# A change to a kernel

A Trainium2 kernel in Tile. Each change is traced through the code before it is run; then its result is given, and at the end why.

## The inputs

From the reference program:

~~~python
D_MODEL = 1024
BATCH = 1
SEQ = 1024
DEPTH = 1
DEC_BATCH = 8
DEC_SEQ = 1
PAST_LEN = 256
PAGE_SIZE = 128
HEAD_DIM = 64
HPG = 4
GROUPS = ((128, 1), (512, 4), (2048, 16))
N_HEADS = len(GROUPS) * HPG
ATTN_W = N_HEADS * HEAD_DIM
ATTN_OUT_W = HPG * HEAD_DIM
D_CONV = D_MODEL
CONV_K = 31
D_FF = int(math.ceil(8 * D_MODEL / 3 / 256)) * 256
D_PLE = 256
N_BUCKETS = 32
MAX_DIST = 2048
BLK = 128
EPS = 1e-6
NEG = -1e30
SCALE = HEAD_DIM ** -0.5
IN_SPLITS = (ATTN_W, 2 * ATTN_W, 3 * ATTN_W, 3 * ATTN_W + 2 * D_CONV)
IN_W = 3 * ATTN_W + 2 * D_CONV + 2 * D_MODEL
kernel_name = 'hybrid_dilated_attn_conformer_conv_decoder_step'
_drawn_inputs = setup_inputs
def setup_inputs(seed: int = 0) -> dict:
    key = jax.random.key(seed)
    ks = jax.random.split(key, 32)
    f32 = jnp.float32
    def nrm(k, shape, scale):
        return scale * jax.random.normal(k, shape, f32)
    def gain(k, shape):
        return 1.0 + 0.05 * jax.random.normal(k, shape, f32)
    cl = [min(w, PAST_LEN) for (w, _) in GROUPS]
    return {
        'x_prompt': nrm(ks[0], (BATCH, SEQ, D_MODEL), 1.0),
        'x_sample': nrm(ks[1], (DEC_BATCH, DEC_SEQ, D_MODEL), 1.0),
        'p_prompt': nrm(ks[2], (DEPTH, BATCH, SEQ, D_PLE), 1.0),
        'p_sample': nrm(ks[3], (DEPTH, DEC_BATCH, DEC_SEQ, D_PLE), 1.0),
        'cache_kv_w128': nrm(ks[4], (DEPTH, DEC_BATCH, cl[0], 2, HPG, HEAD_DIM), 1.0),
        'cache_kv_w512': nrm(ks[5], (DEPTH, DEC_BATCH, cl[1], 2, HPG, HEAD_DIM), 1.0),
        'cache_kv_w2048': nrm(ks[6], (DEPTH, DEC_BATCH, cl[2], 2, HPG, HEAD_DIM), 1.0),
        'state_conv': nrm(ks[7], (DEPTH, DEC_BATCH, CONV_K - 1, D_CONV), 0.5),
        'rel_bias': nrm(ks[8], (N_BUCKETS, N_HEADS), 0.5),
        'norm_mix_pre': gain(ks[9], (DEPTH, D_MODEL)),
        'w_in': nrm(ks[10], (DEPTH, D_MODEL, IN_W), D_MODEL ** -0.5),
        'conv_w': nrm(ks[11], (DEPTH, CONV_K, D_CONV), CONV_K ** -0.5),
        'conv_b': nrm(ks[12], (DEPTH, D_CONV), 0.02),
        'conv_ln_g': gain(ks[13], (DEPTH, D_CONV)),
        'conv_ln_b': nrm(ks[14], (DEPTH, D_CONV), 0.02),
        'w_conv_out': nrm(ks[15], (DEPTH, D_CONV, D_MODEL), D_CONV ** -0.5),
        'w_attn_out': nrm(ks[16], (DEPTH, ATTN_OUT_W, D_MODEL), ATTN_OUT_W ** -0.5),
        'w_out': nrm(ks[17], (DEPTH, D_MODEL, D_MODEL), D_MODEL ** -0.5),
        'norm_mix_post': gain(ks[18], (DEPTH, D_MODEL)),
        'norm_ffn_pre': gain(ks[19], (DEPTH, D_MODEL)),
        'w_ffn_in': nrm(ks[20], (DEPTH, D_MODEL, 2 * D_FF), D_MODEL ** -0.5),
        'w_ffn_out': nrm(ks[21], (DEPTH, D_FF, D_MODEL), D_FF ** -0.5),
        'norm_ffn_post': gain(ks[22], (DEPTH, D_MODEL)),
        'ple_norm': gain(ks[23], (DEPTH, D_MODEL)),
        'w_ple_gate': nrm(ks[24], (DEPTH, D_MODEL, D_MODEL), D_MODEL ** -0.5),
        'w_ple_proj': nrm(ks[25], (DEPTH, D_PLE, D_MODEL), D_PLE ** -0.5),
    }
def setup_inputs(seed=0):
    import zlib
    import numpy as np
    out = dict(_drawn_inputs(seed))
    spreads = {}
    factors = {'conv_ln_b': 3.47, 'ple_norm': 23.245}
    for name, (base, spread) in spreads.items():
        noise = np.random.default_rng([zlib.crc32(name.encode()), seed]).standard_normal(out[name].shape)
        drawn = base * np.exp(spread * noise) if base else spread * noise
        out[name] = jnp.asarray(drawn.astype(out[name].dtype))
    for name, factor in factors.items():
        out[name] = (out[name] * factor).astype(out[name].dtype)
    return out
~~~

## The kernel

This version passes the check below. Parts that the changes do not touch are left out, as marked.

~~~python
from collections import deque
from contextlib import ExitStack
import numpy as np
import concourse.bass as bass
import concourse.tile as tile
from concourse import mybir
from concourse._compat import with_exitstack
from concourse.masks import make_identity
F32 = mybir.dt.float32
F32R = mybir.dt.float32r
AF = mybir.ActivationFunctionType
ALU = mybir.AluOpType
AX = mybir.AxisListType
P = 128
S = 1024
NS = 8
T = S + NS
D = 1024
KT = D // P
DFF = 2816
# ... lines 21 to 25 left out
SLOT = 1032
NSLOT = 43
NRAW = 3
BUD = 2.95
RATE = 0.74
DONE = 0
CYCLES = [x for i in range(6) for x in (("t", i), ("u", i + 2))]
QC = ((0, 258), (258, 258), (516, 258), (774, 258))
LC = ((0, 344), (344, 344), (688, 344))
QN = 258
NH = DFF // P
CLASSIC = 3
# ... lines 38 to 53 stand in the diff
    PSUM = bass.MemoryType.PSUM
    def pool(name, bufs, space=None):
        if space is None:
            return ctx.enter_context(tc.tile_pool(name=name, bufs=bufs))
        return ctx.enter_context(tc.tile_pool(name=name, bufs=bufs, space=space))
    const = pool("const", 1)
    actp = pool("actp", NSLOT)
    rawp = pool("rawp", NRAW)
    scp = pool("scp", 4)
    rlp = pool("rlp", 6)
    colp = pool("colp", 4)
    dram = pool("dram", 1, bass.MemoryType.DRAM)
    psg = pool("psg", 3, PSUM)
    psa = pool("psa", 1, PSUM)
    uid = [0]
    def nm(s):
        uid[0] += 1
        return f"{s}_{uid[0]}"
    def act(s, dt=F32):
        return actp.tile([P, SLOT], dt, tag="act", name=nm(s))
    def sc(s, shape=(P, 512)):
        return scp.tile(list(shape), F32, tag="sc", name=nm(s))
    def rl(s):
        return rlp.tile([P, CW], F32, tag="rl", name=nm(s))
    gtags = deque(["g"])
    def bank():
        gtags.rotate(-1)
        t = gtags[-1]
        return (psg if t == "g" else psa).tile([P, 512], F32, tag=t, name=nm("g"))
# ... lines 83 to 87 left out
        return psa.tile([P, 512], F32, tag=mtags[-1], name=nm("m"))
# ... lines 89 to 98 left out
    V, A, G, SY = (Engine(e) for e in (nc.vector, nc.scalar, nc.gpsimd, nc.sync))
    TE = nc.tensor
    caches = [ins["cache_kv_w128"][0], ins["cache_kv_w512"][0], ins["cache_kv_w2048"][0]]
    state = ins["state_conv"]
    xT_in, pT_in = ins["xT"], ins["pT"]
    w_in, w_conv_out, w_out = ins["w_in"], ins["w_conv_out"], ins["w_out"]
    w_ffn_in, w_ple_gate = ins["w_ffn_in"], ins["w_ple_gate"]
    w_attn_out, w_ffn_out, w_ple_proj = ins["w_attn_out"], ins["w_ffn_out"], ins["w_ple_proj"]
    yT, kTo, vTo = outs["yT"], outs["kT"], outs["vT"]
    kvs = outs["kvs"]
    cvp, cvs = outs["cvp"], outs["cvs"]
    def scratch(name, shape):
        return dram.tile(list(shape), F32, name=name)
    d_gA = scratch("d_gA", (KT, P, T))
    d_gB = scratch("d_gB", (KT, P, T))
# ... lines 114 to 119 stand in the diff
    d_row = scratch("d_row", (4, SLOT))
    d_bias = scratch("d_bias", (P, 4, SLOT))
    d_sbias = [scratch(f"d_sbias{g}", (NS, n, 4)) for g, n in enumerate((128, 64, 16))]
    d_qkv = scratch("d_qkv", (3, NS, 16, 768))
    ident = const.tile([P, P], F32, name="ident")
    make_identity(nc, ident)
    onesD = const.tile([P, 1], F32, name="onesD")
    V.memset(onesD, 1.0 / D)
    mhalf = const.tile([P, 4], F32, name="mhalf")
    V.memset(mhalf, -0.5)
    mhalf2 = const.tile([P, 4], F32, name="mhalf2")
    ysp = const.tile([P, KT, NS], F32, name="ysp")
# ... lines 132 to 140 left out
    def w_cols(w, c0, nk=KT):
        wq.append((w[c0 // P], nk))
        return len(wq) - 1
    def w_rows(w, k):
        wq.append((w[k * P:(k + 1) * P, :].rearrange("p (f m) -> p f m", m=P), 8))
        return len(wq) - 1
    def w_pair(w, ks, half):
        srcs = [w[k * P:(k + 1) * P, :].rearrange("p (b h c) -> p b h c", b=2, h=2)[:, :, half] for k in ks]
        wq.append((srcs, None))
        return len(wq) - 1
    raws = {}
    def load_weight():
        j = w_emitted[0]
        src, n = wq[j]
        r = rawp.tile([P, 8 * P], F32, tag="raw", name=nm("raw"))
        if n is None:
            for i, x in enumerate(src):
# ... lines 158 to 162 left out
    def fetch(j):
# ... lines 164 to 167 left out
        return raws.pop(j)
    def ensure(i):
        i = min(i, len(wq) - 1)
        while w_emitted[1] <= i:
            while w_emitted[0] < min(w_emitted[1] + NRAW, len(wq)):
                load_weight()
            j = w_emitted[1]
            r, n = raws.pop(j), wq[j][1]
            hi, lo = act("wh", F32R), act("wl", F32R)
            A.activation(hi[:, :n * P], r[:, :n * P], AF.Copy)
            V.tensor_sub(lo[:, :n * P], r[:, :n * P], hi[:, :n * P].bitcast(F32))
            wt[j] = tuple(x[:, :n * P].rearrange("p (k m) -> p k m", m=P) for x in (hi, lo))
            w_emitted[1] += 1
    def W(i):
        return wt[i]
    bg = deque()
    credit = [0]
    def pump(us):
        credit[0] += us
        while credit[0] > 0 and bg:
            try:
                credit[0] -= next(bg[0]) or 1.0
            except StopIteration:
                bg.popleft()
# ... lines 192 to 194 left out
    def tick(us):
        if chains:
            ch = chains[0]
            ch[1] += us * RATE
            while ch[1] > 0:
                try:
                    v = next(ch[0])
                except StopIteration:
                    chains.popleft()
                    break
                ch[1] -= v
                if v >= WAITS and len(chains) > 1:
                    beside(chains[1], v)
    def beside(ch, us):
        while us > 0:
            try:
                v = next(ch[0])
# ... lines 212 to 217 left out
    def finish(key):
        while any(ch[2] == key for ch in chains):
            tick(5)
# ... lines 221 to 224 left out
    def mm3(ps, n, hi_w, lo_w, xh, xl, first, last, more=False):
        TE.matmul(ps, hi_w, xh, start=first, stop=False, skip_group_check=more)
        TE.matmul(ps, hi_w, xl, start=False, stop=False, skip_group_check=more)
        TE.matmul(ps, lo_w, xh, start=False, stop=last, skip_group_check=more)
    def gemm_bank(wi, xs, c, nk=KT, mid=None, at=MID):
        t0, n = rng(c)
        ps = bank()
        sp = W(wi)
        for k in range(nk):
            if k == at and mid is not None:
                mid()
            if k == MID and mids:
                mids.popleft()()
            xh, xl = xs[k]
            mm3(ps[:, :n], n, sp[0][:, k], sp[1][:, k],
                xh[:, t0:t0 + n], xl[:, t0:t0 + n], k == 0, k == nk - 1)
        while later:
            later.popleft()()
        return ps
    def gemm_bank_rows(wis, f, xs, c):
        t0, n = rng(c)
        ps = bank()
        nk = len(wis)
        for k in range(nk):
            xh, xl = xs[k]
            sp = W(wis[k])
            mm3(ps[:, :n], n, sp[0][:, f], sp[1][:, f],
                xh[:, t0:t0 + n], xl[:, t0:t0 + n], k == 0, k == nk - 1)
        return ps
    def split_to(src, hi, lo, c):
        t0, n = rng(c)
        A.activation(hi[:, t0:t0 + n], src, AF.Copy)
# ... lines 257 to 260 left out
    def token_rstd(acc, c):
        ps = misc()
# ... lines 263 to 265 left out
        V.tensor_reduce(cs, ps[:, :3 * P].rearrange("p (b f) -> p b f", f=P), axis=AX.X, op=ALU.add)
        r0 = colp.tile([P, 3], F32, tag="col", name=nm("r0"))
        V.tensor_scalar(r0, cs, 1.0 / D, EPS, op0=ALU.mult, op1=ALU.add)
# ... lines 269 to 271 left out
    def bcast_cols(r1, c):
        rb = misc()
        for b, o in tok_blocks(c):
            TE.transpose(rb[:, o:o + P], r1[:, b:b + 1].to_broadcast([P, P]), ident)
        return rb
    class SumSq:
        def __init__(self, c, parts=1):
            self.n, self.acc = rng(c)[1], [None] * parts
        def add(self, f, src):
            n, e = self.n, f % len(self.acc)
            if self.acc[e] is None:
                self.acc[e] = rl("acc")
                A.activation(self.acc[e][:, :n], src, AF.Square)
                return
            sq = rl("sq")
            A.activation(sq[:, :n], src, AF.Square)
            V.tensor_add(self.acc[e][:, :n], self.acc[e][:, :n], sq[:, :n])
# ... lines 289 to 293 left out
    def split_alt(src, hi, lo, c, f):
        t0, n = rng(c)
        A.activation(hi[:, t0:t0 + n], src, AF.Copy)
        V.tensor_sub(lo[:, t0:t0 + n], src, hi[:, t0:t0 + n].bitcast(F32))
    def split_scaled(src, g, hi, lo, c):
        t0, n = rng(c)
# ... lines 300 to 302 left out
    def chunk_slots(name):
        sl = [act(name) for _ in range(4)]
        return sl, [sl[f // 2][:, f % 2 * CW:(f % 2 + 1) * CW] for f in range(KT)]
    def load_chunk(sl, src, c, i0=0):
        t0, n = rng(c)
        for i, s in enumerate(sl[i0:], i0):
# ... lines 309 to 313 left out
    for i in range(2):
        wi_gate[i] = w_cols(w_in, U0 + D + i * P)
        wi_a[i] = w_cols(w_in, U0 + i * P)
    for kind, i in CYCLES:
        if kind == "u":
            wi_gate[i] = w_cols(w_in, U0 + D + i * P)
            wi_a[i] = w_cols(w_in, U0 + i * P)
        else:
            g, hp = triples[i]
            for j in range(3):
                wi_qkv[i, j] = w_cols(w_in, j * 768 + g * 256 + hp * P)
    wi_gB = [w_cols(w_in, U0 + 3 * D + i * P) for i in range(KT)]
    wi_gA = [w_cols(w_in, U0 + 2 * D + i * P) for i in range(KT)]
    wi_A = [w_rows(w_attn_out, k) for k in range(2)]
    wi_C = [w_cols(w_conv_out, i * P) for i in range(KT)]
    wi_O = [w_cols(w_out, i * P) for i in range(KT)]
    wi_cl = [(w_cols(w_ffn_in, j * P), w_cols(w_ffn_in, DFF + j * P)) for j in range(CLASSIC)]
    wi_st = {}
# ... lines 332 to 338 stand in the diff
        for half in range(2):
            for i in range(g, g + PER):
# ... lines 341 to 349 stand in the diff
    def load_x(c):
        xin[c] = chunk_slots("xin")
        load_chunk(xin[c][0], xT_in, c)
    hs = [(act("hh", F32R), act("hl", F32R)) for _ in range(KT)]
    rbx = [rl("rb0"), rl("rb1")]
    def load_raw(n):
        while w_emitted[0] < n:
            load_weight()
    def norm_sums(c):
        sq = SumSq(c, 2)
        for f in range(KT):
            sq.add(f, xin[c][1][f][:, :CH[c][1]])
        return sq.total()
    def norm_factor(r1, c):
        rb = bcast_cols(r1, c)
        A.activation(rbx[c], rb[:, :CW], AF.Copy)
    def norm_apply(c, fs, rb):
        t0, n = CH[c]
        last = None
        for f in list(fs) + [None]:
            if f is not None:
                hf = rl("hf")
                V.scalar_tensor_tensor(hf[:, :n], xin[c][1][f][:, :n], vec(V_MIXPRE, f), rb[:, :n],
                                       op0=ALU.mult, op1=ALU.mult)
                A.activation(hs[f][0][:, t0:t0 + n], hf[:, :n], AF.Copy)
            if last is not None:
                h, g = last
                V.tensor_sub(hs[g][1][:, t0:t0 + n], h[:, :n], hs[g][0][:, t0:t0 + n].bitcast(F32))
            last = (hf, f)
    def norm_plain(c, f):
        split_scaled(xin[c][1][f], vec(V_MIXPRE, f), hs[f][0], hs[f][1], c)
    def setup():
        nonlocal mtags
        mtags = deque(ALLM)
        strow = [act("strow") for _ in range(2)]
        for i in range(2):
            SY.dma_start(strow[i][:120, :D], state[i * 4:(i + 1) * 4].rearrange("b t c -> (b t) c"))
        for cp in range(4):
# ... lines 388 to 393 left out
            pr = sc("stp")
# ... lines 395 to 399 left out
            V.tensor_reduce(ysp[:, cp * 2:cp * 2 + 2, :],
                            pr[:, :480].rearrange("p (c b t) -> p c b t", c=2, t=30),
                            axis=AX.X, op=ALU.add)
            for e in range(2):
                ct = cp * 2 + e
                V.tensor_scalar(ysp[:, ct], ysp[:, ct], vec(V_CONVB, ct), None, op0=ALU.add)
# ... lines 406 to 408 left out
        oh = sc("oh", (32, 390))
        SY.dma_start(oh, ins["oh"])
        ps, pc = misc(), misc()
# ... lines 412 to 417 left out
        for g, o in enumerate((127, 511, 768)):
# ... lines 419 to 424 left out
        for g, d in enumerate(d_sbias):
# ... lines 426 to 433 left out
        for g in range(2):
            b = act("bias")
            SY.dma_start(b[:, :1024].rearrange("p (h k) -> p h k", h=4), skewed(g * 384 + 127, P, 256))
            biases.append(b)
# ... lines 438 to 443 left out
        biases.append(b)
        yield
        for d, per, o in zip(d_sbias, (8, 4, 1), (0, 32, 48)):
# ... lines 447 to 455 left out
    def conv(ct, z, t38):
# ... lines 457 to 459 left out
        for d in range(1, 31):
            V.scalar_tensor_tensor(ya[:, d:S], z[:, :S - d], taps[:, ct, 30 - d:31 - d], ya[:, d:S],
                                   op0=ALU.mult, op1=ALU.add)
            yield 1.2
        V.scalar_tensor_tensor(ya[:, S:T], t38[:, 30:38], taps[:, ct, 30:31], ysp[:, ct],
                               op0=ALU.mult, op1=ALU.add)
        ys[ct] = ya
        if ct == 1:
            ysum[0] = act("ysum")
            V.tensor_add(ysum[0][:, :T], ys[0][:, :T], ya[:, :T])
        elif ct > 1:
            V.tensor_add(ysum[0][:, :T], ysum[0][:, :T], ya[:, :T])
        yield 1.3
    def pos_views(dst, src, g, t0, n):
        npr = min(n, S - t0)
        if g == 0:
            yield dst[:, t0:t0 + npr], src[:, :npr]
        elif g == 1:
            l0, nl = t0 // 4, npr // 4
            yield (dst[:, :S].rearrange("p (r l) -> p l r", r=4)[:, l0:l0 + nl, :],
                   src[:, :npr].rearrange("p (l r) -> p l r", r=4))
        else:
            l0, nl = t0 // 16, npr // 16
            dv = dst[:, :S].rearrange("p (j r i l) -> p l j i r", j=2, r=4, i=2)
# ... lines 484 to 499 left out
    class Unit:
        def __init__(self, g, hp, n, qT, kT, vtok, oT):
# ... lines 502 to 504 left out
            self.last = self.blks[-1] == 7
# ... lines 506 to 512 left out
        def qk(self):
# ... lines 514 to 524 left out
            for i, half in enumerate(self.halves):
                self.e[i] = e = sc("E")
                for blk in half:
                    o, nk = cols[blk]
                    for h in range(2):
# ... lines 530 to 537 left out
                        V.tensor_tensor_reduce(ev, sp[h][:, o:o + nk], bv, op0=ALU.add, op1=ALU.min,
                                               scale=-1.0, scalar=3e38, accum_out=nm_)
                        A.activation(ev, ev, AF.Exp, scale=-1.0, bias=nm_, accum_out=l_)
        def pt(self, i):
            ps = psa.tile([P, 512], F32, tag="PT", name=nm("PT"))
# ... lines 543 to 548 left out
            self.p[i] = p = sc("PTs")
            if self.g == 2 or self.prev(half[0]):
                A.activation(p, ps, AF.Copy)
            else:
                A.activation(p.rearrange("p (h b q) -> p h b q", h=2, b=2)[:, :, 1],
                             ps.rearrange("p (h b q) -> p h b q", h=2, b=2)[:, :, 1], AF.Copy)
        def pv(self):
# ... lines 556 to 558 left out
            for i, blk in enumerate(self.blks):
# ... lines 560 to 567 left out
            if g == 0:
                dst, src = oT[:, b0 * P:(b0 + 2) * P], ps[:, :256]
            elif g == 1:
                dst, src = oT[:, :S].rearrange("p (l r) -> p r l", r=4)[:, b0 // 2], ps[:, :256]
            else:
                dst = oT[:, :S].rearrange("p (l j i r) -> p j r i l", j=2, i=2, r=4)[:, b0 // 4]
                src = ps.rearrange("p (r i l) -> p r i l", r=4, i=2)
            A.activation(dst, src, AF.Copy)
            if self.last:
# ... lines 577 to 582 left out
    def attn_slot():
        while mids:
            mids.popleft()()
        u = flight[0]
        if u is not None and u.p[0] is None:
            u.pt(0)
            mids.append(lambda: u.pt(1))
            return
        if u is not None:
            u.pv()
        flight[0] = steps.popleft() if steps else None
        if flight[0] is not None:
            flight[0].qk()
    def attn_busy():
        return bool(steps) or flight[0] is not None
    def attn_steps(g, hp, qT, kT, vtok, oT):
        steps.extend(Unit(g, hp, n, qT, kT, vtok, oT) for n in range(4 if g < 2 else 2))
    def qkv_out(i):
        g, hp = triples[i]
        ps = misc()
        TE.transpose(ps[:24, :P], held["s"], ident)
        r = sc("nrow", (24, P))
        A.activation(r, ps[:24, :P], AF.Copy)
# ... lines 606 to 611 left out
    def kv_prompt_out(g, hp, dst, srcT):
        d = dst[g][hp]
        if g == 0:
            SY.dma_start(d, srcT[:, S - P:S])
        elif g == 1:
# ... lines 617 to 620 left out
    def to_tok(srcT, name):
        tok = act(name)
        for b0 in range(0, 8, 4):
            ps = misc() if b0 == 0 else psa.tile([P, 512], F32, tag="PT", name=nm("m"))
            for e in range(4):
                TE.transpose(ps[:, e * P:(e + 1) * P], srcT[:, (b0 + e) * P:(b0 + e + 1) * P], ident)
            A.activation(tok[:, b0 * P:(b0 + 4) * P], ps, AF.Copy)
        return tok
    held = {}
    def triple_bank(i, j, c):
        g, hp = triples[i]
        t0, n = CH[c]
        if c == 0:
            held[j] = act("qkv"[j] + "T")
            if j == 0:
                held["s"] = colp.tile([P, 24], F32, tag="samp", name=nm("samp"), bufs=2)
        ps = gemm_bank(wi_qkv[i, j], hs, c)
        for dst, src in pos_views(held[j], ps, g, t0, n):
            A.activation(dst, src, AF.Copy, scale=0.125 if j == 0 else 1.0)
        if c == 2:
            A.activation(held["s"][:, j * NS:(j + 1) * NS], ps[:, S - t0:T - t0], AF.Copy,
                         scale=0.125 if j == 0 else 1.0)
    def triple_done(i):
# ... lines 644 to 651 left out
        if i == 5:
            bg.append(sample_attention())
    ohl = []
    def sample_attention():
# ... lines 656 to 664 left out
        def load_kv(qi, t):
# ... lines 666 to 669 left out
            elif qi == 2:
# ... lines 671 to 677 left out
        for qi in range(4):
# ... lines 679 to 686 left out
            V.tensor_reduce(score[:, qi * 4:(qi + 1) * 4, :],
                            kt[:, :1024].rearrange("p (s h d) -> p s h d", s=4, d=64),
                            axis=AX.X, op=ALU.add)
# ... lines 690 to 694 left out
        ps = misc()
# ... lines 696 to 700 left out
        ps = misc()
# ... lines 702 to 708 left out
        V.tensor_reduce(l4, score.rearrange("p s h -> p h s"), axis=AX.X, op=ALU.add)
        yield
        acc = act("sacc")
        for qi in range(4):
# ... lines 713 to 717 left out
            dst = acc[:, :256] if qi == 0 else acc[:, 256:512]
            V.tensor_reduce(dst, kt[:, :1024].rearrange("p (s f) -> p f s", s=4), axis=AX.X, op=ALU.add)
# ... lines 720 to 726 left out
        ps = misc()
# ... lines 728 to 735 left out
    def combine(beside):
        st = act("stt")
        def load_o(hp):
            o3 = [act("ogl") for _ in range(3)]
# ... lines 740 to 743 left out
        for _ in range(W1):
            yield next(beside)
# ... lines 746 to 759 left out
        fac = st[:, 288:384]
        for g in range(3):
            V.tensor_mul(fac[:, g * 32:(g + 1) * 32].rearrange("p (h b) -> p b h", h=4), stats[g][:, :, :4], den)
        yield
        ps = misc()
        TE.transpose(ps[:96, :P], fac, ident)
        A.activation(st[:96, 384:384 + P], ps[:96, :P], AF.Copy)
        for _ in range(2):
            yield next(beside)
        SY.dma_start(d_fac.rearrange("g h b p -> (g h b) p"), st[:96, 384:384 + P])
        for _ in range(3):
            yield next(beside)
        def load_f(hp):
            f3 = [act("fb") for _ in range(3)]
# ... lines 774 to 779 left out
        for _ in range(W2):
            yield next(beside)
        for hp in range(2):
# ... lines 783 to 788 left out
            V.tensor_copy(o3[0][:, S:T], osm[:, hp])
# ... lines 790 to 793 left out
            A.activation(hi[:, :T], o[:, :T], AF.Copy)
            for _ in range(W3 if hp == 0 else 0):
                yield next(beside)
            V.tensor_sub(lo[:, :T], o[:, :T], hi[:, :T].bitcast(F32))
            ohl.append((hi, lo))
# ... lines 799 to 801 left out
    def u_evac(i, c, sig, ps, rb=None):
        n = CH[c][1]
        s = rl("sg")
        if rb is not None:
            V.tensor_mul(s, ps[:, :n], rb)
            A.activation(s, s, AF.Sigmoid)
            V.tensor_mul(s, s, rb)
# ... lines 809 to 811 left out
    def a_evac(i, c, sig, zs, ps):
        t0, n = CH[c]
# ... lines 814 to 817 left out
        s = sig.pop((i, c))
# ... lines 819 to 823 left out
        def rows():
            ps = misc()
            TE.transpose(ps[:38, :P], t38, ident)
            r = sc("zrow", (38, P))
            A.activation(r, ps[:38, :P], AF.Copy)
            SY.dma_start(cvp[:, i * P:(i + 1) * P], r[:30, :])
            SY.dma_start(cvs[:, 29, i * P:(i + 1) * P], r[30:38, :])
        later.append(rows)
        bg.append(conv(i, z, t38))
# ... lines 833 to 836 left out
    def u_pair(i):
        sig, zs = {}, {}
        for c in range(3):
            ensure(wi_gate[i] + 1)
            u_banks(i, c, sig)
            if c == 1:
                next(copies, None)
            if c == DONE and done:
                triple_done(done.pop())
            pump(BUD)
        for c in range(3):
            ensure(wi_a[i] + 1)
            a_banks(i, c, sig, zs)
            attn_slot()
            if c == 1:
                next(copies, None)
            pump(BUD)
    def first_pairs():
# ... lines 855 to 868 left out
        ensure(0)
# ... lines 870 to 876 left out
        ensure(2)
# ... lines 878 to 882 left out
        ensure(3)
# ... lines 884 to 899 left out
        rb = []
        a0 = gemm_bank(wi_a[0], hs, 1, mid=lambda: rb.append(bcast_cols(r2, 2)))
        norm_apply(2, range(2), rb[0])
        a_evac(0, 1, sig, zs, a0)
        g1 = gemm_bank(wi_gate[1], hs, 1)
        norm_apply(2, range(2, KT), rb[0])
# ... lines 906 to 909 left out
        ensure(4)
        for i in range(2):
            u_evac(i, 2, sig, gemm_bank(wi_gate[i], hs, 2))
            norm_apply(0, range(3 + 3 * i, 6 + 2 * i), rbx[0])
            a_evac(i, 2, sig, zs, gemm_bank(wi_a[i], hs, 2))
            ensure(wi_a[1] + 2 + i)
        norm_apply(1, range(KT), rbx[1])
        xin.clear()
        pinned[0] = False
        mtags, gtags = deque(["m"]), deque(["g"])
    def triple(i):
        for j in range(3):
            for c in (0, 2, 1) if i == 0 and j == 0 else range(3):
# ... lines 923 to 929 stand in the diff
            attn_slot()
        done.append(i)
    def cache_copies():
        for g in range(3):
            Lg = caches[g].shape[1]
            for b in range(NS):
                tc.keep_in_program_order(
                    SY.dma_start(kvs[g][b, :Lg - 1].rearrange("s t h d -> s (t h d)"),
                                 caches[g][b, 1:].rearrange("s t h d -> s (t h d)")))
                yield
        for b in range(NS):
            tc.keep_in_program_order(SY.dma_start(cvs[b, :29, :], state[b, 1:, :]))
            yield
    copies = cache_copies()
# ... lines 944 to 948 left out
    def layer_norm():
        def centre(c):
# ... lines 951 to 955 left out
            for f in range(KT):
                yv = ys[f][:, t0:t0 + n]
                V.tensor_sub(yv, yv, mb[:, :n])
                sq.add(f, yv)
# ... lines 960 to 965 left out
        def scale(c):
            t0, n = CH[c]
            rb = bcast_cols(factors[c], c)
            yield
            for f in range(KT):
                yv = ys[f][:, t0:t0 + n]
                V.scalar_tensor_tensor(yv, yv, vec(V_LNG, f), rb[:, :n], op0=ALU.mult, op1=ALU.mult)
                s = rl("sw")
                A.activation(s[:, :n], yv, AF.Sigmoid, bias=vec(V_LNB, f))
                V.scalar_tensor_tensor(yv, yv, vec(V_LNB, f), s[:, :n], op0=ALU.add, op1=ALU.mult)
# ... lines 976 to 981 left out
    def attn_done():
        nonlocal mtags, gtags
        mtags, gtags = deque(["m", "O", "PT", "S1"]), deque(["g", "g", "g", "S0"])
        bg.append(combine(layer_norm()))
    rest = [attn_done]
    for wis, dst in ((wi_gB, d_gB), (wi_gA, d_gA)):
        for i in range(KT):
            for c in range(3):
                ensure(wis[i] + 1)
                t0, n = CH[c]
                ps = gemm_bank(wis[i], hs, c)
                s = rl("sg")
                A.activation(s[:, :n], ps[:, :n], AF.Sigmoid)
                SY.dma_start(dst[i, :, t0:t0 + n], s[:, :n])
                if attn_busy():
                    attn_slot()
# ... lines 998 to 1004 stand in the diff
        for c in range(3):
            t0, n = CH[c]
            for f in range(KT):
                split_alt(ys[f][:, t0:t0 + n], ss[f][0], ss[f][1], c, f)
                yield
    bg.append(swish())
    ensure(wi_A[1])
    mA = [act("mA") for _ in range(KT)]
    for c in range(3):
        t0, n = CH[c]
        for f in range(KT):
            ga = rl("ga")
            SY.dma_start(ga[:, :n], d_gA[f, :, t0:t0 + n])
            ps = gemm_bank_rows(wi_A, f, ohl, c)
            V.tensor_mul(mA[f][:, t0:t0 + n], ps[:, :n], ga[:, :n])
            if c == 1 and f == 0:
                ensure(wi_C[0])
            pump(1)
    drain_bg()
    def blocks(wis, fn, per, nc_=3):
        for b0 in range(0, len(wis), per):
            blk = wis[b0:b0 + per]
            for c in range(nc_):
                for e, wi in enumerate(blk):
                    if c == 0:
                        ensure(wi + (1 if e + 1 < len(blk) else 0))
                    fn(b0 + e, wi, c)
                    if c == nc_ - 1:
                        ensure(blk[-1] + 1 + min(e, 3))
    mtags, gtags = deque(["m"]), deque(["g", "S0", "g", "S1", "g", "PT", "O"])
    mixs = [None] * KT
    def c_bank(f, wi, c):
        t0, n = CH[c]
        if c == 0:
            mixs[f] = act("mh", F32R), act("ml", F32R)
        gb = rl("gb")
        SY.dma_start(gb[:, :n], d_gB[f, :, t0:t0 + n])
        ps = gemm_bank(wi, ss, c)
# ... lines 1043 to 1045 left out
    blocks(wi_C, c_bank, 3)
    def residual_norm(c, mv, rb, v_post, d_res, sq2, per):
        t0, n = c
        for f in range(KT):
# ... lines 1050 to 1055 left out
            V.scalar_tensor_tensor(m, m, vec(v_post, f), rb[:, :n], op0=ALU.mult, op1=ALU.mult)
            V.tensor_add(m, m, res[:, f % per * n:(f % per + 1) * n])
            sq2.add(f, m)
            yield f, m
    ms = [act("mo") for _ in range(KT)]
    def m_c(f, ci):
        t0, n = LC[ci]
# ... lines 1063 to 1065 left out
    def mix_chain(q, sq):
        c = LC[q]
        t0, n = c
        r1 = token_rstd(sq.total(), c)
        yield 3
        rb = bcast_cols(r1, c)
        sq2 = SumSq(c)
        for f, m in residual_norm(c, lambda f: m_c(f, q), rb, V_MIXPOST, xT_in, sq2, 3):
# ... lines 1074 to 1077 left out
        rb = bcast_cols(r1, c)
        for f in range(KT):
            m = m_c(f, q)
            V.scalar_tensor_tensor(m, m, vec(V_FFNPRE, f), rb[:, :n], op0=ALU.mult, op1=ALU.mult)
            split_alt(m, mixs[f][0], mixs[f][1], c, f)
            yield 0.95
    tsum = [[None] * 4 for _ in range(2)]
    def token_sums(p):
        for j in range(3):
            tsum[p][j] = act("th", F32R), act("tl", F32R)
        for k in range(4):
            b11, b12, b21, b22 = (m_q(f, 2 * p + h) for f in (k, k + 4) for h in range(2))
            t = [rl("t") for _ in range(3)]
            for x, a, b in ((0, b12, b11), (2, b22, b12), (1, b22, 0), (3, b21, 1)):
# ... lines 1092 to 1097 left out
                A.activation(hi, t[x][:, :QN], AF.Copy)
                V.tensor_sub(lo, t[x][:, :QN], hi.bitcast(F32))
                yield 0.7
    def fourth_sums(p):
        for k in range(4):
            src = m_q(k, 2 * p + 1)
            hi, lo = (y[:, (2 * p + 1) * QN:(2 * p + 2) * QN] for y in h2[k])
            A.activation(hi, src, AF.Copy)
            V.tensor_sub(lo, src, hi.bitcast(F32))
            yield 0.35
    accs = [None] * 4
    def o_bank(f, wi, q):
        c = LC[q]
        if f == 0:
            accs[q] = SumSq(c)
        ps = gemm_bank(wi, mixs, c)
        A.activation(m_c(f, q), ps[:, :c[1]], AF.Copy)
        accs[q].add(f, m_c(f, q))
        tick(3.4)
        if f == KT - 1:
            chains.append([mix_chain(q, accs[q]), 0, q])
            if q == 2:
                for p in range(2):
                    chains.append([token_sums(p), 0, ("t", p)])
    blocks(wi_O, o_bank, 8)
    h2 = mixs
    def hidden_plain(j, q):
        wg, wu = wi_cl[j]
        c = LC[q]
        n = c[1]
        finish(q)
        ps = gemm_bank(wg, h2, c)
        s = rl("sl")
        A.activation(s[:, :n], ps[:, :n], AF.Silu)
        tick(3.4)
        ps = gemm_bank(wu, h2, c)
        V.tensor_mul(s[:, :n], ps[:, :n], s[:, :n])
        SY.dma_start(d_h[j, :, c[0]:c[0] + n], s[:, :n])
        tick(3.0)
    prods = {}
    def prepare(j):
# ... lines 1139 to 1142 left out
        def split(src, hi, lo):
            A.activation(hi, src, AF.Copy)
# ... lines 1145 to 1151 left out
        s1, s2 = sc("s1"), sc("s2")
# ... lines 1153 to 1159 left out
        s3 = sc("s3")
# ... lines 1161 to 1164 left out
        s4 = sc("s4")
# ... lines 1166 to 1175 left out
    class Quad:
        def __init__(self, j, p, pk):
            self.j, self.p, self.t0, self.pk = j, p, 2 * p * QN, pk
            self.banks, self.part = {}, {}
        def piece(self, i):
            return self.pk[:, self.t0 + i * QN:self.t0 + (i + 1) * QN]
# ... lines 1182 to 1187 left out
        def product(self, m):
            if m == 4:
                finish(("u", self.p))
            if m in OPENS:
                self.banks[BANK[m]] = bank()[:, :QN]
            ps = self.banks[BANK[m]]
            wh, wl = prods[self.j][m]
            for k in range(4):
                xh, xl = self.operand(m, k)
                mm3(ps, QN, wh[:, k * P:(k + 1) * P], wl[:, k * P:(k + 1) * P], xh, xl,
                    k == 0 and m in OPENS, k == 3, m not in OPENS)
        def after(self, m):
            x, v = self.piece(0), self.piece(1)
            ps = self.banks[BANK[m]]
            def keep(name):
                t = rl(name)[:, :QN]
                A.activation(t, ps, AF.Copy)
# ... lines 1205 to 1207 left out
            elif m == 2:
                V.tensor_add(x, self.part[1], ps)
                A.activation(x, x, AF.Silu)
            elif m == 6:
                keep("p6")
            elif m == 5:
                keep("p5")
            elif m == 7:
                w = self.part[5]
                V.tensor_add(w, w, ps)
            elif m == 3:
                V.tensor_add(v, self.part[6], ps)
                A.activation(v, v, AF.Silu)
                V.tensor_mul(v, v, self.part[5])
# ... lines 1222 to 1230 stand in the diff
            ts, th, bh = act("ts"), act("tsh", F32R), act("bh", F32R)
            t2, t1, t3, t4 = (ts[:, q * QN:(q + 1) * QN] for q in range(4))
            V.tensor_sub(t1, b12, b11)
            yield
            V.tensor_sub(t3, b22, b12)
            yield
            V.tensor_sub(t2, b22, t1)
            yield
            V.tensor_sub(t4, b21, t2)
            A.activation(th, ts, AF.Copy)
            yield
            b2 = b[:, t0:t0 + 2 * QN]
            for q in range(2):
                c = slice(q * 2 * QN, (q + 1) * 2 * QN)
                V.tensor_sub(ts[:, c].bitcast(F32R), ts[:, c], th[:, c].bitcast(F32))
                if q:
                    A.activation(bh[:, :QN], b11, AF.Copy)
                    A.activation(bh[:, QN:3 * QN], b2, AF.Copy)
                yield
            SY.dma_start(d[:, 0, :4 * QN], th.bitcast(F32))
            SY.dma_start(d[:, 1, :4 * QN], ts)
            V.tensor_sub(b11.bitcast(F32R), b11, bh[:, :QN].bitcast(F32))
            V.tensor_sub(b2.bitcast(F32R), b2, bh[:, QN:3 * QN].bitcast(F32))
            SY.dma_start(d[:, 0, 4 * QN:], bh[:, :3 * QN].bitcast(F32))
            SY.dma_start(d[:, 1, 4 * QN:5 * QN], b11)
            SY.dma_start(d[:, 1, 5 * QN:], b2)
            yield
    def hidden_strassen(j, nxt, sums):
        pk = packs[j] = act("pk")
        for group in ((0,), (1,)) if j in (CLASSIC, NH - 1) else ((0, 1),):
            quads = []
            for p in group:
                finish(2)
                finish(("t", p))
                quads.append(Quad(j, p, pk))
            for m in ORDER:
                for q in quads:
                    q.product(m)
                    q.after(m)
# ... lines 1270 to 1279 stand in the diff
            ensure(wi_cl[j][1])
            for q in qs:
                hidden_plain(j, q)
    for p in range(2):
        chains.append([fourth_sums(p), 0, ("u", p)])
    hid = {}
    def load_hidden(j):
        r, hi, lo = act("hr"), act("uh", F32R), act("ul", F32R)
        SY.dma_start(r, d_h[j])
        A.activation(hi, r, AF.Copy)
        V.tensor_sub(lo, r, hi.bitcast(F32))
        hid[j] = hi, lo
    def plain_hidden(js):
        for j in js:
            ensure(wi_ff[j])
            yield
            load_hidden(j)
            yield
    wmix, xmix = {}, {}
    def split(src, hi, lo, E, parts=1):
        n = src.shape[1] // parts
        A.activation(hi, src, AF.Copy)
        for i in range(parts):
            a = slice(i * n, (i + 1) * n)
            E.tensor_sub(lo[:, a], src[:, a], hi[:, a].bitcast(F32))
    def mix_weights(g, half, E=G):
        H = 2 * P
        rest = [act("wx", F32R) for _ in range(3)]
        for e in range(PER):
            r = fetch(wi_fs[g * PER + e, half])
            a1, b1, a2, b2 = (r[:, i * H:(i + 1) * H] for i in range(4))
            hi, lo = act("wsh", F32R), act("wsl", F32R)
            sa, sb = sc("sa"), sc("sb")
# ... lines 1313 to 1329 left out
            for i, m in enumerate((6, 5, 7, 3)):
                w[m] = hi[:, i * H:(i + 1) * H], lo[:, i * H:(i + 1) * H]
            yield
    def mix_hidden(g, p):
        rest = [act("ux") for _ in range(3)]
        for e in range(PER):
            d = d_s[g * PER + e, p]
            hi, lo = act("ush"), act("usl")
            if e == 0:
                b = [[y[:, i * QN:(i + 1) * QN] for y in rest[:2]] for i in range(3)]
                for i in range(2):
                    SY.dma_start(rest[i][:, :3 * QN], d[:, i, 4 * QN:])
            else:
                b = [[y[:, 3 * QN:4 * QN] for y in rest[:2]]]
                b += [[rest[2][:, (2 * q + i) * QN:(2 * q + i + 1) * QN] for q in range(2)] for i in range(2)]
                for i in range(2):
                    SY.dma_start(b[0][i], d[:, i, 4 * QN:5 * QN])
                SY.dma_start(rest[2].rearrange("p (q t) -> p q t", q=2), d[:, :, 5 * QN:])
            yield
            SY.dma_start(hi, d[:, 0, :4 * QN])
            SY.dma_start(lo, d[:, 1, :4 * QN])
            x = xmix[g, p, e] = dict(zip((1, 2, 3), b))
            for i, m in enumerate((6, 5, 7, 4)):
                x[m] = hi[:, i * QN:(i + 1) * QN], lo[:, i * QN:(i + 1) * QN]
            yield
    def then(*gens):
        for x in gens:
            yield from x
    prep, sums = prepare(CLASSIC), iter(())
    for j in range(CLASSIC, NH):
        for _ in prep:
            pass
        prep = prepare(j + 1) if j + 1 < NH else then(mix_weights(0, 0, V), mix_hidden(0, 0))
# ... lines 1363 to 1372 stand in the diff
        ps = gemm_bank_rows([wi_ff[j] for j in js], f, [hid[j] for j in js], c)
        fv = fac[f][:, t0:t0 + n]
        V.tensor_add(fv, fv, ps[:, :n])
    class OutQuad:
        def __init__(self, g, p, half, i):
            self.g, self.p, self.half, self.i = g, p, half, i
            f, t0 = half * 2 + i, 2 * p * QN
            for h in (f, f + 4):
                if fac[h] is None:
                    fac[h] = act("fa")
            self.c11, self.c12, self.c21, self.c22 = (
                fac[h][:, t0 + o:t0 + o + QN] for h in (f, f + 4) for o in (0, QN))
            self.banks = {}
        def product(self, m):
            if m in OPENS:
                self.banks[BANK[m]] = bank()[:, :QN]
            ps = self.banks[BANK[m]]
            for e in range(PER):
                wh, wl = (y[:, self.i * P:(self.i + 1) * P] for y in wmix[self.g, self.half, e][m])
                xh, xl = (y.bitcast(F32R) for y in xmix[self.g, self.p, e][m])
                mm3(ps, QN, wh, wl, xh, xl, e == 0 and m in OPENS, e == PER - 1, m not in OPENS)
            c = {1: self.c11, 2: self.c11, 6: self.c12, 3: self.c12, 5: self.c22, 7: self.c22, 4: self.c21}[m]
            if self.g == 0 and m in (1, 6, 5, 4):
# ... lines 1396 to 1401 stand in the diff
        if g + 1 < G_:
# ... lines 1403 to 1410 stand in the diff
            pre = nxt
            quads = [OutQuad(g, p, half, i) for i in range(2)]
            for m in ORDER:
# ... lines 1414 to 1423 stand in the diff
        t0, n = c
        r1 = token_rstd(sq.total(), c)
        yield 2.5
        rb = bcast_cols(r1, c)
        sq2 = SumSq(c)
        hp[ci] = [(act("ph", F32R), act("pl", F32R)) for _ in range(3)]
        for f, m in residual_norm(c, lambda f: fac[f][:, t0:t0 + n], rb, V_FFNPOST, d_x1, sq2, 3):
            hi, lo = (x[:, f % 3 * n:(f % 3 + 1) * n] for x in hp[ci][f // 3])
            g = vec(V_PLE, f)
            A.activation(hi, m, AF.Identity, scale=g)
            V.scalar_tensor_tensor(lo, m, g, hi.bitcast(F32), op0=ALU.mult, op1=ALU.subtract)
            yield 1.8
# ... lines 1436 to 1477 stand in the diff
        for k in range(KT):
# ... lines 1479 to 1504 stand in the diff
    ex = n_b // 2
    d = np.maximum(dist, 1).astype(np.float32)
    large = ex + np.floor(np.log(d / ex) / np.log(max_d / ex) * (n_b - ex)).astype(np.int32)
    large = np.minimum(large, n_b - 1)
    return np.where(dist < ex, dist, large).astype(np.int32)
def _constants():
    oh = np.zeros((32, 3, 130), np.float32)
    for g, (win, dil) in enumerate(GROUPS):
        for i in range(129):
            oh[int(_t5_bucket((128 - i) * dil)), g, i] = 1.0
    cc = np.zeros((P, NS), np.float32)
    p = np.arange(P)
    cc[p, p // 16] = 1.0
    return {"oh": oh.reshape(32, 390), "cc": cc}
_INS = ['x_prompt', 'x_sample', 'p_prompt', 'p_sample', 'cache_kv_w128', 'cache_kv_w512', 'cache_kv_w2048',
        'state_conv', 'rel_bias', 'norm_mix_pre', 'w_in', 'conv_w', 'conv_b', 'conv_ln_g', 'conv_ln_b',
        'w_conv_out', 'w_attn_out', 'w_out', 'norm_mix_post', 'norm_ffn_pre', 'w_ffn_in', 'w_ffn_out',
        'norm_ffn_post', 'ple_norm', 'w_ple_gate', 'w_ple_proj']
_TILED = ('w_in', 'w_conv_out', 'w_out', 'w_ffn_in', 'w_ple_gate')
_VECS = ('norm_mix_pre', 'conv_b', 'conv_ln_g', 'conv_ln_b', 'norm_mix_post', 'norm_ffn_pre',
         'norm_ffn_post', 'ple_norm')
_OUTS = {'yT': (KT, P, T), 'kT0': (2, P, 128), 'kT1': (2, P, 512), 'kT2': (2, P, 1024),
# ... lines 1527 to 1529 left out
def _lay_out(x):
    a = {}
    a['xT'] = np.concatenate([x['x_prompt'][0], x['x_sample'][:, 0]], 0).T.reshape(KT, P, T)
    a['pT'] = np.concatenate([x['p_prompt'][0, 0], x['p_sample'][0, :, 0]], 0).T.reshape(2, P, T)
# ... lines 1534 to 1541 left out
    a['vecs'] = np.stack([x[n][0].reshape(KT, P).T for n in _VECS], 1)
# ... lines 1543 to 1545 left out
def _rows(k, v, g):
    n = k.shape[2]
    r = np.stack([k.reshape(256, n).T, v.reshape(256, n).T], 1)
    if g == 1:
        r = r.reshape(4, n // 4, 2, 256).swapaxes(0, 1)
    elif g == 2:
        r = r.reshape(2, 4, 2, n // 16, 2, 256).transpose(3, 0, 2, 1, 4, 5)
    return np.ascontiguousarray(r).reshape(1, 1, n, 2, 4, 64)
def kernel(**inputs):
# ... lines 1555 to 1560 left out
    for name, a in laid.items():
        arrays[f"in_{name}_dram"] = a
        ins[name] = nc.dram_tensor(f"in_{name}_dram", a.shape, mybir.dt.from_np(a.dtype), kind="ExternalInput").ap()
# ... lines 1564 to 1571 left out
    y = np.ascontiguousarray(o['yT'].reshape(D, T).T)
# ... lines 1573 to 1575 left out
~~~

## The check

Each version is built for the chip and then run in the instruction-level simulator with its race detector on. The run must end, and the outputs must be finite and agree with the reference within bounds. A version can fail by a data race, a semaphore race, a deadlock, NaN or inf, wrong values, a read of memory that it has not written, or a refusal by the build. The simulator fills memory that was never written with NaN and refuses most reads of bytes that still belong to an earlier tile. Tile gives a tile its slot at its first write; tiles of one tag take their slots in the order in which the code first writes them, while other ready work may be reordered; a deadlock over slots is found when the kernel is built.

## Change 1, to the kernel above

~~~diff
--- before.py
+++ after.py
@@ -38,16 +38,15 @@
 W1 = 6
 W2 = 6
 W3 = 4
-NPG = 4
 MID = 5
 WAITS = 2
 MT0 = ["m", "O"]
 GT0 = ["g", "S0", "g", "S1", "g", "PT"]
-LQ = 4
-LAG = 2
-TL = 2
-TP = 2
-PAIRS, PER = 8, 2
+LAG = 1
+TE_, TC = 1.2, 0.15
+TP = 2.2
+WIDE = 7
+PAIRS, PER = 10, 2
 @with_exitstack
 def decoder_step(ctx: ExitStack, tc: tile.TileContext, ins, outs):
     nc = tc.nc
@@ -114,6 +113,7 @@
     d_x1 = scratch("d_x1", (KT, P, T))
     d_h = scratch("d_h", (NH, P, T))
     d_s = scratch("d_s", (PAIRS, 2, P, 2, 7 * QN))
+    d_e = scratch("d_e", (KT, P, T))
     d_o = scratch("d_o", (3, 2, P, S))
     d_st = scratch("d_st", (3, P, 8, 8))
     d_fac = scratch("d_fac", (3, 4, 8, P))
@@ -332,7 +332,7 @@
     for j in range(CLASSIC, NH):
         wi_st[j] = w_cols(w_ffn_in, j * P)
         w_cols(w_ffn_in, DFF + j * P)
-    pairs = [(CLASSIC + 2 * i, CLASSIC + 2 * i + 1) for i in range(PAIRS)]
+    pairs = [(CLASSIC + 2 * i, CLASSIC + 2 * i + 1) for i in range(PAIRS - 1)] + [(CLASSIC - 1, NH - 1)]
     last = [j for j in range(NH) if all(j not in x for x in pairs)]
     wi_ff, wi_fs = {}, {}
     for g in range(0, PAIRS, PER):
@@ -341,9 +341,8 @@
                 wi_fs[i, half] = w_pair(w_ffn_out, pairs[i], half)
     for j in last:
         wi_ff[j] = w_rows(w_ffn_out, j)
-    wi_P = [w_cols(w_ple_gate, i * P) for i in range(NPG)]
     wi_pp = [w_rows(w_ple_proj, k) for k in range(2)]
-    wi_P += [w_cols(w_ple_gate, i * P) for i in range(NPG, KT)]
+    wi_P = [w_cols(w_ple_gate, i * P) for i in range(KT)]
     xin = {}
     def vec(v, f):
         return vecs[:, v, f:f + 1]
@@ -923,7 +922,7 @@
                 ensure(wi_qkv[i, j] + 1)
                 triple_bank(i, j, c)
                 attn_slot()
-                if c == 1:
+                if c == 1 and i:
                     next(copies, None)
                 pump(BUD)
         while attn_busy():
@@ -998,7 +997,8 @@
                 elif rest:
                     rest.pop()()
                 pump(BUD)
-        next(copies, None)
+            if dst is d_gB or i < 2:
+                next(copies, None)
     drain_bg()
     ss = [(act("sh", F32R), act("sl", F32R)) for _ in range(KT)]
     def swish():
@@ -1222,9 +1222,9 @@
             else:
                 V.tensor_mul(x, ps, x)
     packs = {}
-    def pair_sums(i):
+    def pair_sums(i, ps=(0, 1)):
         a, b = (packs[j] for j in pairs[i])
-        for p in range(2):
+        for p in ps:
             t0 = 2 * p * QN
             d = d_s[i, p]
             b11, b12, b21, b22 = (y[:, t0 + o:t0 + o + QN] for y in (a, b) for o in (0, QN))
@@ -1270,10 +1270,6 @@
                     tick(1.3)
                     next(nxt, None)
                     next(sums, None)
-            if j in last:
-                for q in quads:
-                    c = slice(q.t0, q.t0 + 2 * QN)
-                    SY.dma_start(d_h[j, :, c], pk[:, c])
         del prods[j]
     for js, qs in [(range(2), range(2)), ((2,), (0,)), (range(2), (2,)), ((2,), (1, 2))]:
         for j in js:
@@ -1363,10 +1359,12 @@
         hidden_strassen(j, prep, sums)
         for _ in sums:
             pass
-        if (j - CLASSIC) % 2 and (j - CLASSIC) // 2 < PAIRS:
+        if (j - CLASSIC) % 2:
             sums = pair_sums((j - CLASSIC) // 2)
     for _ in prep:
         pass
+    packs[CLASSIC - 1] = act("pk")
+    SY.dma_start(packs[CLASSIC - 1], d_h[CLASSIC - 1])
     fac = [None] * KT
     def ffn_out(js, f, c):
         t0, n = c
@@ -1396,6 +1394,19 @@
                 A.activation(c, ps, AF.Copy)
             else:
                 V.tensor_add(c, c, ps)
+    pTs = []
+    def embeds():
+        for k in range(2):
+            pin, h, l = act("pin"), act("pTh", F32R), act("pTl", F32R)
+            SY.dma_start(pin[:, :T], pT_in[k])
+            yield
+            A.activation(h[:, :T], pin[:, :T], AF.Copy)
+            V.tensor_sub(l[:, :T], pin[:, :T], h[:, :T].bitcast(F32))
+            pTs.append((h, l))
+            yield
+        for wi in wi_pp:
+            ensure(wi)
+            yield
     G_ = PAIRS // PER
     pre = iter(())
     for g in range(G_):
@@ -1403,8 +1414,11 @@
             ahead = [mix_hidden(g, 1), mix_weights(g + 1, 0), mix_hidden(g + 1, 0), mix_weights(g + 1, 1)]
             if g == 0:
                 ahead[0] = then(mix_weights(0, 1, V), ahead[0])
+            elif g == 1:
+                for p in range(2):
+                    ahead[p] = then(ahead[p], pair_sums(PAIRS - 1, (p,)))
         else:
-            ahead = [mix_hidden(g, 1), plain_hidden(last[:1]), plain_hidden(last[1:3]), plain_hidden(last[3:5])]
+            ahead = [mix_hidden(g, 1), plain_hidden(last[:1]), plain_hidden(last[1:]), embeds()]
         for (p, half), nxt in zip(((0, 0), (0, 1), (1, 0), (1, 1)), ahead):
             for _ in pre:
                 pass
@@ -1414,10 +1428,9 @@
                 for q in quads:
                     q.product(m)
                     next(pre, None)
-    for _ in then(pre, plain_hidden(last[5:])):
+    for _ in pre:
         pass
-    wo = [wi_ff[j] for j in last]
-    rbs = [None] * 3
+    rbs = act("rbs")
     hp = [None] * 3
     def last_chain(ci, sq):
         c = LC[ci]
@@ -1436,42 +1449,33 @@
         r1 = token_rstd(sq2.total(), c)
         yield 2
         rb = bcast_cols(r1, c)
-        rbs[ci] = sc("rbs")
-        A.activation(rbs[ci][:, :n], rb[:, :n], AF.Copy)
-    for ci, c in enumerate(LC):
+        A.activation(rbs[:, t0:t0 + n], rb[:, :n], AF.Copy)
+    def last_plain(ci):
+        c = LC[ci]
         accs[ci] = SumSq(c)
-        nf = KT - LQ if ci == 2 else KT
-        for f in range(nf):
+        for f in range(KT):
             ffn_out(last, f, c)
             accs[ci].add(f, fac[f][:, c[0]:c[0] + c[1]])
-            tick(2.9)
-        if nf < KT:
-            t0, n = c
-            pss = [bank() for f in range(nf, KT)]
-            for k, wi in enumerate(wo):
-                (wh, wl), (xh, xl) = W(wi), hid[last[k]]
-                for f, ps in zip(range(nf, KT), pss):
-                    mm3(ps[:, :n], n, wh[:, f], wl[:, f], xh[:, t0:t0 + n], xl[:, t0:t0 + n],
-                        k == 0, k == len(wo) - 1)
-                tick(TL * LQ / len(wo))
-                if k > 1 and k < 5:
-                    ensure(wo[-1] + k - 1)
-            for f, ps in zip(range(nf, KT), pss):
-                fv = fac[f][:, t0:t0 + n]
-                V.tensor_add(fv, fv, ps[:, :n])
-                accs[ci].add(f, fv)
+            tick(TC)
         chains.append([last_chain(ci, accs[ci]), 0, ci])
-    pTs = []
-    def load_p():
-        for k in range(2):
-            pin, h, l = act("pin"), act("pTh", F32R), act("pTl", F32R)
-            SY.dma_start(pin[:, :T], pT_in[k])
-            A.activation(h[:, :T], pin[:, :T], AF.Copy)
-            V.tensor_sub(l[:, :T], pin[:, :T], h[:, :T].bitcast(F32))
-            pTs.append((h, l))
+    def embed(ci, ws):
+        t0, n = c = LC[ci]
+        for f in range(KT):
+            pp = gemm_bank_rows(wi_pp, f, pTs, c)
+            s = rl("pe")
+            A.activation(s[:, :n], pp[:, :n], AF.Copy)
+            SY.dma_start(d_e[f, :, t0:t0 + n], s[:, :n])
+            if f % 4 == 3 and ws:
+                ensure(ws.pop(0))
+            tick(TE_)
+    last_plain(0)
+    embed(0, [])
+    embed(1, wi_P[:1])
+    last_plain(1)
+    embed(2, wi_P[1:3])
+    last_plain(2)
     def p_bank(f, wi, ci):
-        c = LC[ci]
-        t0, n = c
+        t0, n = LC[ci]
         finish(ci)
         ps = bank()
         sp = W(wi)
@@ -1479,26 +1483,23 @@
             xh, xl = (x[:, k % 3 * n:(k % 3 + 1) * n] for x in hp[ci][k // 3])
             mm3(ps[:, :n], n, sp[0][:, k], sp[1][:, k], xh, xl, k == 0, k == KT - 1)
         tick(TP)
-        g = rl("pg")
-        V.tensor_mul(g[:, :n], ps[:, :n], rbs[ci][:, :n])
+        g, pe = rl("pg"), sc("pe")
+        SY.dma_start(pe[:, :n], d_e[f, :, t0:t0 + n])
+        V.tensor_mul(g[:, :n], ps[:, :n], rbs[:, t0:t0 + n])
         A.activation(g[:, :n], g[:, :n], AF.Sigmoid)
-        late.append((f, ci, g))
+        late.append((f, ci, g, pe))
         if len(late) > LAG:
-            embed(*late.popleft())
-    def embed(f, ci, g):
+            add_embed(*late.popleft())
+    def add_embed(f, ci, g, pe):
         t0, n = LC[ci]
-        if not pTs:
-            load_p()
-            ensure(wi_pp[1])
-        pp = gemm_bank_rows(wi_pp, f, pTs, LC[ci])
-        V.tensor_mul(g[:, :n], g[:, :n], pp[:, :n])
+        V.tensor_mul(g[:, :n], g[:, :n], pe[:, :n])
         yv = fac[f][:, t0:t0 + n]
         V.tensor_add(yv, yv, g[:, :n])
         SY.dma_start(yT[f, :, t0:t0 + n], yv)
     late = deque()
-    blocks(wi_P, p_bank, 4)
+    blocks(wi_P, p_bank, WIDE)
     while late:
-        embed(*late.popleft())
+        add_embed(*late.popleft())
 def _t5_bucket(dist):
     n_b, max_d = 32, 2048
     dist = np.asarray(dist).astype(np.int32)
~~~

### Trace

1. The hunks, in order.
- Constants: `NPG`, `LQ`, `TL` go; `LAG = 1`, `TE_`, `TC`, `TP = 2.2`, `WIDE = 7`, `PAIRS = 10`.
- New DRAM scratch `d_e` (8, 128, 1032); `d_s` grows to 10 pairs.
- `pairs` gains `(2, 21)`; `last` changes.
- Weight queue: `wi_pp`, then all eight `wi_P`.
- `triple` and the gate loop: `next(copies, None)` moves.
- `pair_sums` takes `ps`.
- `hidden_strassen` no longer stores `d_h[j]`.
- The condition for `sums` drops `< PAIRS`; `packs[2]` (tag "act") is loaded from `d_h[2]`.
- `embeds()` fills `pTs`; at g = 1 `pair_sums(9, (p,))` joins `ahead`.
- `rbs` becomes one "act" tile.
- `last_plain`, `embed` (writes `d_e`, tag "rl").
- `p_bank` loads `pe` (tag "sc"); blocks of 7.

2. Indices. NH = 2816/128 = 22, CLASSIC = 3. Pairs 0..8 are (3,4) to (19,20), pair 9 is (2,21), and `last = [0, 1]`. `(j - 3) % 2` is odd for the even j from 4 to 20, giving pairs 0..8. At j = 21, 18 % 2 = 0, so `sums` stays the exhausted generator of pair 8. Is any `d_h[j]` read unwritten? `hidden_plain` runs j = 0, 1 on q = 0, 1, 2 and j = 2 on q = 0, 1, 2, and LC covers 3 × 344 = 1032 columns. `load_hidden(0)`, `load_hidden(1)` and the load of `packs[2]` read written columns. The removed `if j in last` block served j = 19..21 and carried stores only.

3. When is `d_s[9]` written and read? G_ = 5. `mix_hidden(g, p)` reads `d_s[2g + e, p]`, so pair 9 belongs to g = 4. `mix_hidden(4, 0)` is `ahead[2]` of g = 3 and `mix_hidden(4, 1)` is `ahead[0]` of g = 4. The writes sit in `ahead[0]` and `ahead[1]` of g = 1; `for _ in pre: pass` drains each at the next step, so both end inside g = 1. Within p = 0 (`t0 = 0`) only columns 0..515 of `a` and `b` are overwritten (`b11`, `b2`); p = 1 uses 516..1031, so the split calls are disjoint. `d_s` is a pool tile; store and load are traced in that order. The DMA sources `b11`, `b2` are views the kernel already used.

4. Weight order. `w_emitted[0]` counts loads, `w_emitted[1]` splits; the body of `fetch` is left out. Queue tail: `wi_fs` of g = 4, `wi_ff[0]`, `wi_ff[1]`, `wi_pp[0..1]`, `wi_P[0..7]`. `mix_weights(4, 1)` is `ahead[3]` of g = 3, drained at step (0,0) of g = 4. `plain_hidden([0])` follows as `ahead[1]`, `[1]` as `ahead[2]`, `ensure(wi_pp)` in `ahead[3]`, then `ensure(wi_P[0])`, `[1]`, `[2]` in `embed`. That is the queue's order. `embeds` has 6 yields and the final `for _ in pre` finishes it before `embed(0, [])`, so `pTs` has two entries.

5. `copies` holds 24 + 8 = 32 items. Lost: three calls in `triple(0)` (c == 1 occurs once for each j) and the old call at the indentation of `for i`, 2 in all. The new call's `if` has 12 spaces, inside `for i`: 8 for `d_gB` plus 2 for `d_gA`, 10 in all. Net +5. Old visible count: 6 triples × 3 = 18, 6 `u_pair` × 2 = 12, plus 2 = 32, which matches. New: 15 + 12 + 10 = 37 ≥ 32, so every copy is issued.

6. `rbs`. `last_chain(ci)` writes `rbs[:, t0:t0+n]` as its last act; `p_bank` calls `finish(ci)` before reading the same columns. `finish` loops until the chain is popped, which follows StopIteration. The three ranges are disjoint, so each read has its writer.

7. `d_e`. `embed(0..2)` each write all 8 f for their columns before `blocks` starts; `p_bank` reads `d_e[f, :, t0:t0+n]` into `pe[:, :344]` of a [128, 512] tile. The source is `s`, an SBUF copy of PSUM `pp`, so no DMA touches PSUM. `V.tensor_mul(g, g, pe)` has two SBUF inputs from partition 0. `gemm_bank_rows(wi_pp, f, pTs, c)` takes 344 columns, within a bank.

8. Tags "rl" (6) and "sc" (4). With LAG = 1 at most two `g` and two `pe` are live; "sc" no longer holds `rbs`. In "rl": `last_plain(1)` holds `accs[1].acc`; chain 0 may hold `sq2.acc`, perhaps a residual tile (lines 1050 to 1055 are left out), and transient `sq`. `embed`'s `s` is released after its store. During `last_plain(2)`: `accs[2]`, chain 1's two, one transient: about 4 to 5. In `p_bank` at ci = 0: two `g`, `accs[2].acc`, chain 1's `sq2`, `sq`: 5, or 6 if the residual is an "rl" tile. Near the limit, not shown above it.

9. Tag "act" (43) in the OutQuad phase, g = 1. Does holding `packs[2]`, `packs[21]` and `ts, th, bh` overrun? `fac` 8. One `mix_weights` set is 3 + 2×2 = 7; one `mix_hidden` set is 7. Step (0,0): live W(1,0), W(1,1), X(1,0), building X(1,1): 28, plus 8, plus packs 2, plus 3 = 41. Step (0,1): W(1,0) and W(1,1) stay for p = 1, X(1,0), X(1,1), building W(2,0): 35 + 8 + 2 = 45, and 3 more for the sums.

10. Step 9 needs its order checked: the old code at step (0,1) would hold 35 + 8 = 43, exactly NSLOT, plus x1 in `ms` if it were live (it goes through `d_x1`). `pre = nxt` is consumed in the same step, so `mix_weights(2, 0)` is traced during (0,1). Its tiles are first written as it yields: with e = 0, `hi`, `lo` and part of `rest`. 14 `next` calls run per step and the generator yields a few times per e, so all 7 tiles of W(2,0) are written early in (0,1). Releases in that step: X(1,0) frees only as the products of (0,1) pass. Those products need no new "act" slot, since `fac[2,3,6,7]` exist from g = 0; they need VectorE `tensor_add(c, c, ps)` to free banks. Tile assigns slots while it schedules and may run other ready work ahead of a write lacking a slot. So W(2,0)'s last tiles and `ts, th, bh` stall until X(1,0)'s 7 slots free at the end of (0,1): 38 with packs, plus 3 = 41. Step (1,0) then builds X(2,0), 7 more, while packs and sums release (36 + 7 = 43). Each stalled write depends on products that need no later slot, so no cycle forms; 45 is a delay.

11. The tail. After g = 4: `fac` 8, `wi_ff` 4, `hid` 4, `pTs` 4, `wi_pp` 4, `hp[0]` 6 = 30, `rbs` 31, `wi_P[0..2]` 37, `hp[1]` up to 43 (residual tiles not counted), with `pTs` and `wi_pp` released after `embed(2)` and `wi_ff`, `hid` after `last_plain(2)`. In `blocks`: 8 + 1 + 7×2 = 23, `hp` up to 18: 41. `ensure(blk[-1] + 1 + min(e, 3))` is clamped to `wi_P[7]`: 43. It fits exactly; `hp` stays for block 2. At step (1,1) of g = 4: W(4,1) 7, X(4,1) 7, 8, 8, `embeds` 10: 40.

12. Block 2 runs f = 7 on three chunks, and the `while late` loop stores the last `yT` piece. `fac[f]` is read by the chains before `add_embed`, through `finish(ci)`. Copies on ScalarE into `rbs` and `s` read PSUM tiles that Tile orders.

13. Weighing. No wrong index, unwritten read or illegal operand was found. The riskiest new access is the load of `d_s[9]`, closed by `ahead[p] = then(ahead[p], pair_sums(PAIRS - 1, (p,)))` draining in g = 1. The remaining risk is a slot deadlock, with "act" at 43 of 43 in the tail and over-subscribed at g = 1, where step 10 finds no cycle. The version is expected to pass.

Verdict before the run: it passes the check (chance of passing: 66 in 100).

### Result

The version deadlocked.

~~~text
DeadlockException: Deadlock detected!
Tile g_1882_14593 (needed by I-14594, InstMatmult from kernel.py::226) is waiting for a slot of tag 'PT' of pool 'psa' (bufs=1); all of that tag's slots are held by g_1865_14445.
Tile g_1887_14638 (needed by I-14639, InstMatmult from kernel.py::226) is waiting for a slot of tag 'S0' of pool 'psa' (bufs=1); all of that tag's slots are held by g_1873_14510.
Tile g_1897_14710 (needed by I-14711, InstMatmult from kernel.py::226) is waiting for a slot of tag 'S1' of pool 'psa' (bufs=1); all of that tag's slots are held by g_1875_14568.
Tile g_1886_14630 (needed by I-14631, InstMatmult from kernel.py::226) is waiting for a slot of tag 'g' of pool 'psg' (bufs=3); all of that tag's slots are held by g_1856_14423, g_1874_14518, g_1881_14583.
Tile fa_1853_14420 (needed by I-14517, InstActivation from kernel.py::95) is waiting for a slot of tag 'act' of pool 'actp' (bufs=43); all of that tag's slots are held by fa_1822_14254, fa_1823_14255, fa_1824_14256, fa_1825_14257, fa_1852_14419, fa_1854_14421, pk_1782_13956, pk_1821_14252, ush_1808_14113, ush_1816_14160, ush_1847_14356, ush_1850_14377, usl_1809_14114, usl_1817_14161, usl_1848_14357, usl_1851_14378, ux_1805_14110, ux_1806_14111, ux_1807_14112, ux_1844_14353, ux_1845_14354, ux_1846_14355, wsh_1789_13978, wsh_1801_14047, wsh_1831_14272, wsh_1839_14315, wsh_1861_14437, wsh_1869_14 [cut]
Tile raw_1900_14742 (needed by I-14743, InstDMACopy from kernel.py::95) is waiting for a slot of tag 'raw' of pool 'rawp' (bufs=3); all of that tag's slots are held by raw_1860_14434, raw_1868_14477, raw_1892_14699.
Tile sa_1930_14988 (needed by I-15002, InstTensorTensor from kernel.py::95) is waiting for a slot of tag 'sc' of pool 'scp' (bufs=4); all of that tag's slots are held by sa_1895_14704, sa_1903_14747, sb_1896_14705, sb_1904_14748.
If the tiles on a line above must be live at the same time, raise bufs= for their tag or give some of them another tag.
[cut]
~~~

## Trying a fix

The "act" line, cut after `wsh_1869`, belongs to g = 0, step (0,1), which steps 9 and 10 did not count. It shows six `fa`, `pk_1782` and `pk_1821`, and 14 tiles of X(0,0) and X(0,1). W(0,0), W(0,1) and W(1,0), partly in the cut tail, add 3 × 7 = 21: 43 slots. `fa_1853` is `fac[6]`, first written in this step, and `fa_1855` follows: demand is 45. X(0,0) frees only after this step's products, whose banks wait for `fac[6]`; the other lines follow. The early load of `packs[CLASSIC - 1]`, plus `packs[NH - 1]` kept for g = 1, added the two. One repair is to hold no pack during g = 0: park 21 in `d_h`, load both inside g = 1's step (0,0), where the base is 36, and run both halves of the sums there.

~~~diff
--- before.py
+++ after.py
@@ -1364,6 +1364,10 @@
     for _ in prep:
         pass
-    packs[CLASSIC - 1] = act("pk")
-    SY.dma_start(packs[CLASSIC - 1], d_h[CLASSIC - 1])
+    SY.dma_start(d_h[NH - 1], packs[NH - 1])
+    def last_packs():
+        for j in pairs[-1]:
+            packs[j] = act("pk")
+            SY.dma_start(packs[j], d_h[j])
+        yield
     fac = [None] * KT
     def ffn_out(js, f, c):
@@ -1416,6 +1420,5 @@
                 ahead[0] = then(mix_weights(0, 1, V), ahead[0])
             elif g == 1:
-                for p in range(2):
-                    ahead[p] = then(ahead[p], pair_sums(PAIRS - 1, (p,)))
+                ahead[0] = then(ahead[0], last_packs(), pair_sums(PAIRS - 1))
         else:
             ahead = [mix_hidden(g, 1), plain_hidden(last[:1]), plain_hidden(last[1:]), embeds()]
~~~

Step (0,1) of g = 0 returns to 35 + 8 = 43. In g = 1, step (0,0) needs 36 + 2 packs + 3 sums tiles = 41; the second half may wait for the first half's stores, which need no slot. `pre` is drained before W(2,0) is traced, and `fac` is complete, so later waits have a way out. The new store covers all 1032 columns of pack 21. The main risk is a second deadlock in the tail, where residual tiles in left-out lines may use "act". Chance of passing: 80 in 100.

The patched version passed the check.

The run confirms that the build places every slot, the tail included, and that the outputs agree; the patched version was not run on a chip. The patch cures the fault by holding neither pack through g = 0. It gives up keeping pack 21 in "act", which costs a store and a reload through `d_h`, and the spread of `pair_sums` over two steps. Its `ps` argument is now unused. No other place to mend is shown.

## Why change 1 failed

The rule comes from the check: a tile takes its slot at its first write, and tiles of one tag take them in code order. So `mix_weights(1, 0)`, traced between the products, can take slots ahead of a `fac` tile whose first write comes later in the step.

Before the change the same step needed 8 + 14 + 21 = 43 slots, exactly `NSLOT`. There was no `packs[2]`, and the last read of `packs[21]` was the store to `d_h`, ahead of the loop.

On a chip. The build stops while the instructions are being ordered, so no program exists and nothing reaches a chip.

The trace in hindsight. Step 9 found 45 against 43 for g = 1, and step 10 closed it with "need no new "act" slot, since `fac[2,3,6,7]` exist from g = 0". That clause names the exception. The printed `if fac[h] is None:` with `fac[h] = act("fa")`, and `self.g == 0 and m in (1, 6, 5, 4)`, show the step where those tiles are still unplaced.

Step 2's "carried stores only" is true of the block, but the step missed that the store had been the last read of `packs[21]`.

Step 10's claim of no cycle at g = 1 was not run: the patched version moves both halves of the sums into step (0,0). The tail lines that step 11 counts are unchanged in the patched version, which passed.

To carry over. When a change adds a tile to a tag that is full or nearly full, or lengthens a tile's life there, count slots on every trip the tile spans, above all the trip where accumulators get their first write. An excess is a mere delay where the work that frees slots can finish without waiting for a slot that the excess itself holds up.
